# A change to a kernel

A Trainium2 kernel in raw Bass. Each change is traced through the code before it is run; then its result is given, and at the end why.

## The inputs

From the reference program:

~~~python
D_MODEL = 1024
BATCH = 1
SEQ = 256
DEPTH = 1
CHUNK = 64
N_META = 16
HEAD_DIM = 64
Q_BLOCK = 128
POOL_WINDOWS = (2, 4, 8, 16)
N_POOL_GROUPS = 4
POOL_WIDTH = D_MODEL // 4
POOL_GROUP = POOL_WIDTH // N_POOL_GROUPS
FOX_HEADS = (3 * D_MODEL // 8) // HEAD_DIM
FOX_WIDTH = FOX_HEADS * HEAD_DIM
SB_HEADS = (3 * D_MODEL // 8) // HEAD_DIM
SB_WIDTH = SB_HEADS * HEAD_DIM
MIX_WIDTH = POOL_WIDTH + FOX_WIDTH + SB_WIDTH
IN_WIDTH = POOL_WIDTH + 3 * FOX_WIDTH + FOX_HEADS + 3 * SB_WIDTH
IN_SPLITS = (
    POOL_WIDTH,
    POOL_WIDTH + FOX_WIDTH,
    POOL_WIDTH + 2 * FOX_WIDTH,
    POOL_WIDTH + 3 * FOX_WIDTH,
    POOL_WIDTH + 3 * FOX_WIDTH + FOX_HEADS,
    POOL_WIDTH + 3 * FOX_WIDTH + FOX_HEADS + SB_WIDTH,
    POOL_WIDTH + 3 * FOX_WIDTH + FOX_HEADS + 2 * SB_WIDTH,
)
D_FF = ((8 * D_MODEL // 3 + 255) // 256) * 256
EPS = 1e-6
DEPTH_2 = 2
D_FF_2 = 4 * D_MODEL
CONV_CH = D_MODEL // 2
CONV_WIDTH = 31
ATTN_HEAD_DIM = 64
MOBA_BLOCK = 256
def setup_inputs(seed=0):
    out = dict(first_inputs(seed))
    for name, value in second_inputs(seed + 1).items():
        if name != "x":
            out[name + "_2"] = value
    return out
def setup_inputs(seed=0):
    import zlib
    import numpy as np
    out = dict(_drawn_inputs(seed))
    spreads = {}
    factors = {'mix_norm_2': 2.914,
     'ab_ln_g_2': 13.902,
     'ab_ln_b_2': 29.233,
     'c_conv_b_2': 22.279,
     'c_b_r_2': 64.0,
     'c_b_i_2': 28.981,
     'mlp_norm_2': 5.035}
    for name, (base, spread) in spreads.items():
        noise = np.random.default_rng([zlib.crc32(name.encode()), seed]).standard_normal(out[name].shape)
        drawn = base * np.exp(spread * noise) if base else spread * noise
        out[name] = __import__('jax').numpy.asarray(drawn.astype(out[name].dtype))
    for name, factor in factors.items():
        out[name] = (out[name] * factor).astype(out[name].dtype)
    return out
~~~

## The kernel

This version passes the check below. Parts that the changes do not touch are left out, as marked.

~~~python
from contextlib import ExitStack
import concourse.bass as bass
from concourse import mybir
F32 = mybir.dt.float32
F32R = mybir.dt.float32r
ALU = mybir.AluOpType
ACT = mybir.ActivationFunctionType
AX = mybir.AxisListType.X
P = 128
DM = 1024
KC = DM // P
SEQ = 256
NMETA = 16
# ... lines 14 to 17 left out
HD = 64
# ... lines 19 to 23 left out
CONV_C = 4
# ... lines 25 to 28 left out
LRU_C = 8.0
FF1 = 2816 // P
FF2 = 4096 // P
R = 4
LOOKAHEAD = R - 1
FINAL_D = 5
FINAL_PAIRS = 3
# ... lines 36 to 39 left out
MLP1 = OUT1 + KC
IN2 = MLP1 + 3 * FF1
MLP2 = IN2 + 20 + KC
IN3 = MLP2 + 2 * FF2
# ... lines 44 to 49 stand in the diff
    return QSCALE if QF <= d < KF or QS <= d < KS else 1.0
def in1_lo(d):
    return NMETA if QF < d < KF or QS <= d < KS else 0
IN1_ORDER = (QF, KF, VF, QF + 1, KF + 1, VF + 1, QF + 2, KF + 2, VF + 2, PU, PU + 1, QS, KS, KS + 1, VS, QS + 1, KS + 2,
# ... lines 54 to 64 left out
OUT2 = IN2 + 20
PAIR_CHUNK = (0, 1, 2, 7)
CONV_CHUNK = 3
# ... lines 68 to 77 stand in the diff
E_IN2 = E_MLP1 + 2 * FF1
E_MLP2 = E_IN2 + 20
E_IN3 = E_MLP2 + FF2
E_MLP3 = E_IN3 + 16
(ACC_OUT1, ACC_MLP1, ACC_OUT2, ACC_MLP2, ACC_OUT3, ACC_MLP3) = range(6)
(A_NORM1, A_MIX1, A_NORM2, A_MIX0, A_CAT2, A_MLP0, A_MIXC, A_LRU, A_MLPC) = range(9)
# ... lines 84 to 91 stand in the diff
       ("c_conv_w_2", LRU_T * KC), ("ab_conv_w_2", CONV_T * CONV_C))
COL = {name: sum(n for _, n in PAR[:i]) for i, (name, _) in enumerate(PAR)}
PAR_N = sum(n for _, n in PAR)
G_PROD = PAR_N
GAIN = {N_NORM1: COL["norm1"], N_NORM2: COL["norm2"], N_MIX0: G_PROD, N_MLP0: COL["mlp_norm_2"],
        N_MIXC: COL["mix_norm_2"] + KC, N_MLPC: COL["mlp_norm_2"] + KC, N_FINAL: COL["final_norm_2"]}
# ... lines 98 to 101 left out
FOX_S, MOBA_S = FOX_HEADS, MOBA_HEADS
FOX_U, MOBA_U = 2 * FOX_S, 2 * MOBA_S
FL_P = HD + FOX_HEADS
# ... lines 105 to 108 left out
def build(nc, slabs, xT, par_in, fbias_in, poolw_in, gatew_in, convw_in, out):
    with ExitStack() as ctx:
        def sb(name, shape, dt=F32):
            return ctx.enter_context(nc.sbuf_tensor(name, shape, dt))
        def sem(name):
            return ctx.enter_context(nc.semaphore(name))
        bank = [ctx.enter_context(nc.psum_tensor(f"bank{i}", [P, 512], F32)) for i in range(8)]
        gemm_bank = bank[0:2]
        acc_bank = bank[2:6]
        stat_bank = bank[6]
        aux_bank = bank[7]
        def half(b, j):
            return b[:, SEQ * (j % 2):SEQ * (j % 2) + SEQ]
        def slot_bank(u):
            return acc_bank[3] if u % 2 else gemm_bank[0]
        def col_bank(i):
            return aux_bank if i == 2 else gemm_bank[i % 2]
# ... lines 126 to 129 left out
        wlo = sb("wlo", [P, R, KC, P], F32R)
        h = sb("h", [P, KC, T1])
        af = sb("af", [P, KC, SEQ])
# ... lines 133 to 139 stand in the diff
        proj = sb("proj", [P, 20, T1])
        hidhi = sb("hidhi", [P, 4, SEQ], F32R)
        hidlo = sb("hidlo", [P, 4, SEQ], F32R)
        tri_r = sb("tri_r", [P, P], F32R)
        ones_r = sb("ones_r", [P, P], F32R)
        par = sb("par", [P, PAR_N + KC])
        fbias = sb("fbias", [FL_P, 1])
        poolw = sb("poolw", [P, 2, HD])
        ident = sb("ident", [P, P])
        ones = sb("ones", [P, P])
        block64 = sb("block64", [P, P])
        eps = sb("eps", [P, 1])
        eps2 = sb("eps2", [P, 1])
# ... lines 153 to 167 left out
        t8 = sb("t8", [P, KC, SEQ])
        cv = t8[:, 0:CONV_C, :]
# ... lines 170 to 192 left out
        lam = sb("lam", [P, 4, KC])
        raw_loaded = [sem(f"raw_loaded{s}") for s in range(R)]
        piece_loaded = [[sem(f"piece_loaded{b}_{i}") for i in range(PIECES)] for b in range(2)]
        piece_hi, piece_lo = sem("piece_hi"), sem("piece_lo")
        hi_done, lo_done, slab_used = sem("hi_done"), sem("lo_done"), sem("slab_used")
        gemm_evac, acc_ready, prod_ready = sem("gemm_evac"), sem("acc_ready"), sem("prod_ready")
        x_loaded = [sem(f"x_loaded{i}") for i in range(KC // 2)]
        par_loaded, small_loaded = sem("par_loaded"), sem("small_loaded")
        consts, gprod = sem("consts"), sem("gprod")
        h_ready, h_final = sem("h_ready"), sem("h_final")
        sq_ready, sum_ready, stat_ready, rstd_ready = sem("sq_ready"), sem("sum_ready"), sem("stat_ready"), sem("rstd_ready")
        plain_sq, plain_sum, plain_stat = sem("plain_sq"), sem("plain_sum"), sem("plain_stat")
        af_ready, ahi_ready, alo_ready = sem("af_ready"), sem("ahi_ready"), sem("alo_ready")
        act_hid, hid_hi, hid_lo = sem("act_hid"), sem("hid_hi"), sem("hid_lo")
        fl_x, fl_ln, cum_ready, cum_t = sem("fl_x"), sem("fl_ln"), sem("cum_ready"), sem("cum_t")
        vT, v_ready = sem("vT"), sem("v_ready")
        s_ready, s_biased, m_ready, p_ready = sem("s_ready"), sem("s_biased"), sem("m_ready"), sem("p_ready")
        p_normed, pT, pT_copied, o_ready = sem("p_normed"), sem("pT"), sem("pT_copied"), sem("o_ready")
        o_copied = sem("o_copied")
        fox_T, fox_T_copied = sem("fox_T"), sem("fox_T_copied")
        z_ready, z_masked, z_ln, l_ready, r_ready = (sem("z_ready"), sem("z_masked"), sem("z_ln"), sem("l_ready"),
                                                     sem("r_ready"))
        sb_ones, sb_hi, sb_lo, sb_sq = sem("sb_ones"), sem("sb_hi"), sem("sb_lo"), sem("sb_sq")
        sb_stat, sb_std = sem("sb_stat"), sem("sb_std")
        r_masked, w_ready, sbo_ready, sbo_copied = sem("r_masked"), sem("w_ready"), sem("sbo_ready"), sem("sbo_copied")
        pool_d, pool_mixed = sem("pool_d"), sem("pool_mixed")
        hsq, hstat, hstd = sem("hsq"), sem("hstat"), sem("hstd")
# ... lines 220 to 231 stand in the diff
        gatew = vtok[:, :, :].rearrange("p a b -> p (a b)")[:, 0:2 * DM].rearrange("p (g c t) -> p g c t", g=2, c=KC)
        flat = proj[:, :, :].rearrange("p c t -> p (c t)")
        sb_bank = (aux_bank, gemm_bank[1])
# ... lines 235 to 266 left out
        def _(pool):
            n = [0]
            def step(ins):
                n[0] += 1
                ins.then_inc(pool_chain, 1)
                pool.wait_ge(pool_chain, n[0])
            def select(buf, op, fill, base, pattern, cm):
                pool.affine_select(out=buf, in_=buf, compare_op=op, fill=fill, base=base,
                                   pattern=pattern, channel_multiplier=cm).then_inc(consts, 1)
            def pair_sums(i, lo=NMETA, n=KC // 2):
                for j in range(n):
# ... lines 278 to 294 stand in the diff
            pair_sums(N_NORM1, 0)
            step(pool.memset(ident[:, :], 0.0))
            select(ident[:, :], ALU.not_equal, 1.0, 0, [[-1, P]], 1)
            step(pool.memset(nsel[:, :, :], 0.0))
            step(pool.affine_select(out=nsel[:, :, :], in_=nsel[:, :, :], compare_op=ALU.not_equal, fill=-1.0, base=0,
# ... lines 300 to 315 left out
            step(pool.memset(zpad[:, :, CONV_T - 1 + SEQ:], 0.0))
            pool.memset(zpad[:, :, 0:CONV_T - 1], 0.0).then_inc(consts, 1)
            pool.wait_ge(gemm_evac, E_IN1 + 2 + IN1_ORDER.index(PU + 1))
            u_ = proj[:, PU:PU + 2, :]
            step(pool.tensor_tensor(win[:, :, 1:], u_[:, :, 1:], u_[:, :, 0:T1 - 1], ALU.add))
# ... lines 321 to 331 stand in the diff
                pool.tensor_tensor(zpad[:, k, CONV_T - 1:CONV_T - 1 + SEQ], proj[:, k, NMETA:], sq[:, k, NMETA:], ALU.mult)\
                    .then_inc(z_pad, 1)
                if i == 0:
# ... lines 335 to 340 left out
            pool.wait_ge(conv, CONV_C - 1)
# ... lines 342 to 344 left out
            pool.tensor_tensor(sq[:, 4, NMETA:], sq[:, 5, NMETA:], cv[:, 0, :], ALU.add).then_inc(ln_sum, 1)
            pool.wait_ge(ln_sq, 2)
            step(pool.tensor_tensor(sq[:, 6, NMETA:], sq[:, 0, NMETA:], sq[:, 1, NMETA:], ALU.add))
            pool.wait_ge(ln_sq, 3)
            step(pool.tensor_tensor(sq[:, 5, NMETA:], sq[:, 6, NMETA:], sq[:, 2, NMETA:], ALU.add))
            pool.wait_ge(ln_sq, 4)
            pool.tensor_tensor(sq[:, 6, NMETA:], sq[:, 5, NMETA:], sq[:, 3, NMETA:], ALU.add).then_inc(ln_sum, 1)
# ... lines 352 to 366 stand in the diff
            chain = [0]
            def link(ins):
                chain[0] += 1
                ins.then_inc(act_chain, 1)
                act.wait_ge(act_chain, chain[0])
# ... lines 372 to 379 stand in the diff
                    act.wait_ge(slab_used, n + R * q - R + 1)
                act.activation(whi[:, n % R, :, :], raw[:, n % R, :, :], ACT.Copy).then_inc(hi_done, 1)
            def split_ahead(n, q=0):
                if n not in EARLY and n + LOOKAHEAD < NSLABS:
                    split(n + LOOKAHEAD, q)
# ... lines 385 to 389 left out
            def residual_squares(i, j):
                if i == N_MIX0:
                    for k in (j, j + 1):
                        act.activation(sq[:, k, NMETA:], h[:, k, NMETA:], ACT.Square, scale=gg[:, k:k + 1]).then_inc(sq_ready, 1)
                else:
                    act.activation(sq[:, j:j + 2, NMETA:], h[:, j:j + 2, NMETA:], ACT.Square).then_inc(sq_ready, 2)
            def residual_hi(i, lo=NMETA):
                for k in range(KC):
                    act.wait_ge(h_ready, KC * (i - 1) + k + 1)
# ... lines 399 to 405 stand in the diff
            def squares(lo=NMETA):
                for k in range(0, KC, 2):
# ... lines 408 to 413 stand in the diff
            def norm_factor(i, src, lo=NMETA):
                act.wait_ge(stat_ready, i + 1)
                inverse_root(rstd[:, lo:], std[:, lo:], src, DM).then_inc(rstd_ready, 1)
            def operand_hi(s, f, k):
                act.wait_ge(af_ready, KC * f + k + 1)
                act.activation(row_operand(s, k)[0], af[:, k, :], ACT.Copy).then_inc(ahi_ready, 1)
            def values(i, dst, bank):
                act.wait_ge(vT, i + 1)
                act.activation(vtok[:, 0:2, dst:dst + P], bank[:, 0:2 * P].rearrange("p (a b) -> p a b", a=2), ACT.Copy)
                act.activation(vtok[0:NMETA, 2, dst:dst + P], bank[0:NMETA, 2 * P:3 * P], ACT.Copy).then_inc(v_ready, 1)
# ... lines 424 to 452 left out
            for i in range(PIECES):
                act.wait_ge(x_loaded[i], 16)
                for k in (2 * i, 2 * i + 1):
                    g = GAIN[N_NORM1] + k
                    act.activation(ahi[:, k, :], h[:, k, :], ACT.Copy, scale=par[:, g:g + 1]).then_inc(ahi_ready, 1)
                for b in range(2):
# ... lines 459 to 464 stand in the diff
            act.wait_ge(consts, 3)
            norm_factor(N_NORM1, stat_bank[:, 0:T1], 0)
            for n in range(IN1, IN1 + FOX_READY + 1):
                split_ahead(n)
                if n == IN1 + 2:
# ... lines 470 to 472 left out
                    act.activation(lf[:, 3, :], lf[:, 2, :], ACT.Ln, bias=1.0).then_inc(fl_ln, 1)
# ... lines 474 to 479 left out
            act.activation(ones_r[:, :], ones[:, :], ACT.Copy).then_inc(sb_ones, 1)
            values(0, 0, acc_bank[2])
            values(1, P, acc_bank[3])
            for u in range(ROW1_SLOT + KC):
# ... lines 484 to 492 left out
                if u in SB_COPY:
# ... lines 494 to 497 left out
                    act.activation(sq[:, 3 + p, NMETA:], y[:, 5 + p, :], ACT.Square).then_inc(sb_sq, 1)
                if u in FOX_COPY:
                    p = FOX_COPY[u]
                    act.wait_ge(o_ready, 2 * p + 2)
                    act.activation(y[:, 2 + p, :], half(stat_bank, p), ACT.Copy).then_inc(o_copied, 1)
                    act.wait_ge(o_copied, p + 1)
                    act.activation(sq[:, p, NMETA:], y[:, 2 + p, :], ACT.Square).then_inc(hsq, 1)
# ... lines 505 to 513 left out
                if u in FOX_STAT:
                    p = FOX_STAT[u]
                    act.wait_ge(hstat, p + 1)
                    inverse_root(sq[:, p, NMETA:], sq[:, p, NMETA:], half(stat_bank, p), HD).then_inc(hstd, 1)
# ... lines 518 to 527 left out
                if u in SB_STAT:
                    p = SB_STAT[u]
                    act.wait_ge(sb_stat, p + 1)
                    inverse_root(sq[:, 3 + p, NMETA:], sq[:, 3 + p, NMETA:], sbs_bank[p], HD).then_inc(sb_std, 1)
                if u in SB_LN:
# ... lines 533 to 538 left out
                    act.activation(sbt, sbt, ACT.Ln, bias=1.0).then_inc(z_ln, 1)
# ... lines 540 to 544 left out
            def swiglu(f, n, q=0, row=True):
                split_ahead(n, 3 * q)
                act.wait_ge(gemm_evac, E_MLP1 + 2 * f + 1 + 8 * q)
                act.activation(hid[:, f % 2, :], hidg[:, f % 2, :], ACT.Silu).then_inc(act_hid, 1)
# ... lines 549 to 560 left out
            swiglu(FF1 - 2, IN2 - 7, row=False)
            swiglu(FF1 - 1, IN2 - 5)
            split_ahead(IN2 - 2)
# ... lines 564 to 573 stand in the diff
                    k = GLU_ORDER[i // 2]
                    act.wait_ge(gemm_evac, E_IN2 + i + 1)
                    act.activation(sq[:, k, NMETA:], proj[:, 4 + k, NMETA:], ACT.Sigmoid).then_inc(glu, 1)
            exp_ln_tables()
            act.wait_ge(plain_stat, 1)
            act.wait_ge(rstd_ready, RS0[N_MIX0] + 1)
            inverse_root(r1[:, :], std[:, NMETA:], half(stat_bank, 1), DM).then_inc(rstd_ready, 1)
            n = IN2 + len(IN2_FIRST)
            for u in range(MOBA_U + 3):
# ... lines 583 to 598 left out
                if u >= 6 and u % 4 == 2:
                    pair = u // 4 - 1
                    act.wait_ge(o_ready, FOX_S + 2 * pair + 2)
                    act.activation(af[:, PAIR_CHUNK[pair], :], aux_bank[:, 0:SEQ], ACT.Copy).then_inc(af_ready, 1)
                if 2 <= u <= 2 * CONV_C - 2 and u % 2 == 0:
                    i = u // 2
                    act.wait_ge(conv_summed, i)
                    act.activation(cv[:, GLU_ORDER[i], :], half(acc_bank[3], i), ACT.Copy).then_inc(conv, 1)
                if u == LN_MEAN_STEP:
                    for k in range(CONV_C):
                        act.wait_ge(ln_dev, k + 1)
                        act.activation(sq[:, k, NMETA:], cv[:, k, :], ACT.Square).then_inc(ln_sq, 1)
# ... lines 611 to 622 stand in the diff
                operand_hi(A_CAT2, F_CAT2, i)
                split_ahead(OUT2 + i)
            exp_ln_tables()
            link(act.activation(lam[:, 0, :], par[:, COL["c_lambda_2"]:COL["c_lambda_2"] + KC], ACT.Abs))
            link(act.activation(lam[:, 1, :], lam[:, 0, :], ACT.Exp, scale=-1.0))
            act.activation(lam[:, 2, :], lam[:, 1, :], ACT.Ln, bias=1.0).then_inc(lam_ln, 1)
# ... lines 629 to 654 left out
            def gates(k):
                act.wait_ge(lru_sum, k + 1)
                for g, (dst, name) in enumerate(((sq[:, k, NMETA:], "c_b_r_2"), (y[:, k, :], "c_b_i_2"))):
                    b = COL[name] + k
                    act.activation(dst, half(acc_bank[k % 4], g), ACT.Sigmoid, bias=par[:, b:b + 1]).then_inc(lru_gate, 1)
# ... lines 660 to 666 stand in the diff
            for i in range(2 * KC):
                if IN3 + i < OUT3 - 1:
                    split_ahead(IN3 + i)
                if i < KC:
                    w, b = COL["c_conv_w_2"] + KC * (LRU_T - 1) + i, COL["c_conv_b_2"] + i
                    act.wait_ge(gemm_evac, E_IN3 + i + 1)
                    act.activation(af[:, i, :], proj[:, 8 + i, NMETA:], ACT.Identity, scale=par[:, w:w + 1],
                                   bias=par[:, b:b + 1]).then_inc(tap0, 1)
                if 2 <= i < KC + 2:
                    gates(i - 2)
                if i == 10:
                    for j in range(KC):
                        act.activation(proj[:, 8 + j, NMETA:], sq[:, j, NMETA:], ACT.Exp, scale=lam[:, 3, j:j + 1])\
# ... lines 680 to 694 stand in the diff
            split_ahead(MLP3 - 1)
            exp_ln_tables()
            residual_hi(N_MLPC)
            split_early(MLP3)
            norm_factor(N_MLPC, stat_bank[:, 0:SEQ])
            squared_relu_mlp(MLP3, E_MLP3)
            residual_hi(N_FINAL)
            for k in range(FINAL_D, KC):
                g = GAIN[N_FINAL] + k
                act.activation(af[:, k, :], h[:, k, NMETA:], ACT.Copy, scale=par[:, g:g + 1]).then_inc(scaled, 1)
            norm_factor(N_FINAL, stat_bank[:, 0:SEQ])
        @block.vector
        def _(dve):
# ... lines 708 to 711 left out
                dve.wait_ge(dve_chain, chain[0])
            def split(n, q=0):
                dve.wait_ge(hi_done, n + 1 + R * q)
# ... lines 715 to 724 stand in the diff
            def operand_lo(s, k):
                dve.wait_ge(ahi_ready, KC * s + k + 1)
                hi, lo = row_operand(s, k)
                dve.tensor_tensor(lo, af[:, k, :], hi.bitcast(F32), ALU.subtract).then_inc(alo_ready, 1)
            def residual_lo(i, s, k, lo=NMETA):
                g = GAIN[i] + k
                dve.wait_ge(ahi_ready, KC * s + k + 1)
                dve.scalar_tensor_tensor(alo[:, k, lo:], h[:, k, lo:], par[:, g:g + 1], ahi[:, k, lo:].bitcast(F32),
                                         ALU.mult, ALU.subtract).then_inc(alo_ready, 1)
# ... lines 734 to 744 left out
            def take(n, src, d, scale=1.0, lo=NMETA, ahead=True):
                dve.wait_ge(slab_used, n + 1)
                dve.scalar_tensor_tensor(proj[:, d, lo:], src[:, lo:T1], scale, rstd[:, lo:],
                                         ALU.mult, ALU.mult).then_inc(gemm_evac, 1)
                if ahead:
                    split_ahead(n)
# ... lines 751 to 761 left out
            def normalized(s, s0, keys):
# ... lines 763 to 765 left out
                for hd in range(2):
                    pr = prob[:, 2 * (s % 2) + hd, 0:n]
                    dve.tensor_scalar(pr, pr, rinv[:, u + hd:u + hd + 1], None, ALU.mult).then_inc(p_normed, 1)
# ... lines 769 to 771 left out
                        maxima(u // 2, s0, keys, biased)
                    else:
                        normalized(u // 2, s0, keys)
# ... lines 775 to 780 stand in the diff
                    if i < PIECES - 1:
                        dve.wait_ge(piece_hi, 2 * i + b + 1)
                    else:
# ... lines 784 to 791 left out
            dve.wait_ge(rstd_ready, RS0[N_NORM1] + 1)
            dve.wait_ge(small_loaded, 32)
            dve.wait_ge(slab_used, IN1 + 1)
            dve.tensor_tensor(lf[:, 4, :], gemm_bank[0][0:FL_P, 0:T1], rstd[0:FL_P, :], ALU.mult).then_inc(gemm_evac, 1)
            dve.wait_ge(gemm_evac, E_IN1 + 1)
            dve.tensor_scalar(lf[:, 0, :], lf[:, 4, :], fbias[:, 0:1], None, ALU.add).then_inc(fl_x, 1)
            split_ahead(IN1)
            for n in range(IN1 + 1, IN1 + FOX_READY + 1):
                d = IN1_ORDER[n - IN1 - 1]
                take(n, in1_bank(n - IN1), d, in1_scale(d), in1_lo(d))
                if n == IN1 + 5:
# ... lines 803 to 805 left out
                    dve.tensor_tensor_scan(cum[:, :], lf[:, 1, :], zero6[:, :], 0.0, ALU.add, ALU.add).then_inc(cum_ready, 1)
# ... lines 807 to 812 left out
            dve.tensor_scalar(cumT[:, :], aux_bank[:, 0:2 * FOX_HEADS], 1.0, None, ALU.mult).then_inc(cum_t, 1)
            dve.wait_ge(cum_t, 2)
            def head_norm(k):
                g = COL["fox_out_gain"] + k
                dve.scalar_tensor_tensor(af[:, 2 + k, :], y[:, 2 + k, :], par[:, g:g + 1], sq[:, k, NMETA:],
                                         ALU.mult, ALU.mult).then_inc(af_ready, 1)
            for u in range(ROW1_SLOT + KC):
# ... lines 820 to 837 left out
                if u in SB_SP:
# ... lines 839 to 842 left out
                    dve.scalar_tensor_tensor(sbs, sbz[p % 2], 0.0, sbt, ALU.max, ALU.add).then_inc(l_ready, 1)
# ... lines 844 to 856 left out
                if u == 7:
                    dve.wait_ge(pool_mixed, 1)
                    for c in range(2):
                        g = COL["pool_scale"] + c
                        dve.tensor_scalar(af[:, c, :], half(aux_bank, c), par[:, g:g + 1], None, ALU.mult).then_inc(af_ready, 1)
# ... lines 862 to 877 left out
            dve.wait_ge(rstd_ready, RS0[N_NORM2] + 1)
            def swiglu(f, n, q=0, row=True):
                dve.wait_ge(slab_used, n + 1 + 12 * q)
                src = aux_bank if f == 1 else gemm_bank[0]
                dve.tensor_tensor(hidg[:, f % 2, :], src[:, NMETA:T1], rstd[:, NMETA:], ALU.mult).then_inc(gemm_evac, 1)
                split_ahead(n, 3 * q)
                dve.wait_ge(slab_used, n + 2 + 12 * q)
                dve.tensor_tensor(hidu[:, f % 2, :], gemm_bank[1][:, NMETA:T1], rstd[:, NMETA:], ALU.mult).then_inc(gemm_evac, 1)
                dve.wait_ge(gemm_evac, E_MLP1 + 2 * f + 2 + 8 * q)
                dve.wait_ge(act_hid, f + 1 + 4 * q)
                dve.tensor_tensor(hid2[:, f % 2, :], hidu[:, f % 2, :], hid[:, f % 2, :], ALU.mult).then_inc(prod_ready, 1)
# ... lines 889 to 907 left out
            dve.wait_ge(rstd_ready, RS0[N_MIX0] + 1)
            def final_residual(k):
                if k == 0:
                    dve.wait_ge(rstd_ready, RS0[N_MIX0] + 2)
                g = COL["final_norm"] + k
                dve.scalar_tensor_tensor(h[:, k, NMETA:], h[:, k, NMETA:], par[:, g:g + 1], r1[:, :],
                                         ALU.mult, ALU.mult).then_inc(h_final, 1)
# ... lines 915 to 933 left out
            def alibi_bias(s, hd, dst):
                t, n = s % 2, MOBA_N[s % 2]
                slope = 2.0 ** (-8.0 * (2 * (s // 2) + hd + 1) / MOBA_HEADS)
                return dve.scalar_tensor_tensor(dst, dist[:, t, 0:n], -slope, gemm_bank[hd][:, 0:n],
                                                ALU.mult, ALU.add)
            n = IN2 + len(IN2_FIRST)
            for u in range(MOBA_U + 3):
                if u == max(IN2_STEP) + 1:
# ... lines 942 to 948 stand in the diff
                if u in IN2_STEP:
                    c = IN2_STEP[u]
                    take(n, acc_bank[n % 2], c, QSCALE if 8 <= c < 12 else 1.0, ahead=n < OUT2 - 1)
                    n += 1
                if u in OUT2_STEP:
                    split_ahead(n)
                    n += 1
                if u in CAT2_STEP and u > max(IN2_STEP) + 1:
# ... lines 957 to 962 stand in the diff
                    dve.wait_ge(ln_mean, 1)
                    dve.wait_ge(conv_taps, 1)
                    for k in range(CONV_C):
                        dve.scalar_tensor_tensor(cv[:, k, :], half(acc_bank[3], 0), -1.0 / (CONV_C * P), cv[:, k, :],
                                                 ALU.mult, ALU.add).then_inc(ln_dev, 1)
# ... lines 968 to 973 stand in the diff
            def squared_relu(f, n, e0, m0, q=0, row=True):
                dve.wait_ge(slab_used, n + 1 + 4 * q)
                dve.scalar_tensor_tensor(hid[:, f % 2, :], col_bank(f)[:, NMETA:T1], 0.0, rstd[:, NMETA:],
                                         ALU.max, ALU.mult).then_inc(gemm_evac, 1)
                split_ahead(n, q)
                dve.wait_ge(gemm_evac, e0 + f + 1 + 2 * q)
                dve.tensor_tensor(hid2[:, f % 2, :], hid[:, f % 2, :], hid[:, f % 2, :], ALU.mult).then_inc(prod_ready, 1)
# ... lines 981 to 987 left out
            def squared_relu_mlp(base, e0, m0):
# ... lines 989 to 996 left out
                squared_relu(FF2 - 1, base + 2 * FF2 - 4, e0, m0)
                split_ahead(base + 2 * FF2 - 2)
            squared_relu_mlp(MLP2, E_MLP2, FF1)
            link(dve.memset(proj[:, 8:16, NMETA - LRU_T + 1:NMETA], 0.0))
            dve.wait_ge(lam_ln, 1)
# ... lines 1002 to 1023 stand in the diff
                if 1 <= i <= KC:
                    k = i - 1
                    dve.wait_ge(tap0, k + 1)
                    for t in range(LRU_T - 1):
                        w = COL["c_conv_w_2"] + KC * t + k
                        x0 = NMETA - LRU_T + 1 + t
                        ins = dve.scalar_tensor_tensor(af[:, k, :], proj[:, 8 + k, x0:x0 + SEQ], par[:, w:w + 1],
                                                       af[:, k, :], ALU.mult, ALU.add)
                        if t < LRU_T - 2:
                            link(ins)
                    ins.then_inc(af_ready, 1)
                if i == 11:
# ... lines 1036 to 1052 stand in the diff
            dve.wait_ge(rstd_ready, RS0[N_MLPC] + 1)
            squared_relu_mlp(MLP3, E_MLP3, FF1 + FF2)
            acc_add(ACC_MLP3, NSLABS - 1, N_FINAL, None)
            dve.wait_ge(h_ready, KC * (ACC_MLP3 + 1))
# ... lines 1057 to 1060 left out
            dve.wait_ge(rstd_ready, RS0[N_FINAL] + 1)
            dve.wait_ge(scaled, KC - FINAL_D)
            for k in range(0, KC, 2):
                dve.tensor_tensor(y[:, k:k + 2, :], af[:, k:k + 2, :],
                                  rstd[:, NMETA:].rearrange("p (a t) -> p a t", a=1).broadcast_to((P, 2, SEQ)),
                                  ALU.mult).then_inc(fin_ready, 1)
        @block.tensor
        def _(pe):
            def three(dst, n, j, xh, xl, start=False, stop=False):
                hi, lo = whi[:, n % R, j, :], wlo[:, n % R, j, :]
# ... lines 1071 to 1080 left out
            def first_columns(n, s, lo=NMETA):
                if n > IN1:
                    slab_ready(n + 1)
                for k in range(KC):
# ... lines 1085 to 1090 left out
                    for b in range(2):
                        dst, slot = gemm_bank[b][:, lo:T1], (n + b) % R
# ... lines 1093 to 1095 left out
                for k in range(KC):
                    pe.wait_ge(alo_ready, KC * s + k + 1)
                    for b in range(2):
                        dst, slot = gemm_bank[b][:, lo:T1], (n + b) % R
# ... lines 1100 to 1116 left out
            def last_rows(f, n, m):
                pe.wait_ge(hid_lo, m + 2)
                slab_ready(n + 1)
                for j in range(KC):
                    dst = half(acc_bank[j // 2], j)
# ... lines 1122 to 1126 left out
            def stats(i, lo=NMETA):
                dst = half(stat_bank, 0) if lo else stat_bank[:, 0:T1]
                if i == N_FINAL:
                    for j in range(FINAL_PAIRS):
                        pe.wait_ge(sum_ready, SUM0[i] + j + 1)
                        pe.matmul(dst, ones[:, :], sq[:, 2 * j, lo:], start=(j == 0), stop=False)
                    for k in range(2 * FINAL_PAIRS, KC):
                        pe.wait_ge(sq_ready, KC * i + k + 1)
# ... lines 1135 to 1144 stand in the diff
                pe.matmul(half(stat_bank, 1), ones[:, :], t8[:, 0, :], start=True, stop=True).then_inc(plain_stat, 1)
            def values(c, bank):
                for j, m in enumerate(FOX_TILES[1]):
                    ins = pe.transpose(bank[0:m, P * j:P * j + P], proj[:, c, P * j:P * j + m], ident[:, :])
# ... lines 1149 to 1218 left out
            def sb_scores(p):
                if p == 0:
                    pe.wait_ge(af_ready, KC * F_MIX1 + 2)
# ... lines 1222 to 1261 left out
            for u in range(ROW1_SLOT + KC):
# ... lines 1263 to 1275 left out
                if u == 7:
                    pe.wait_ge(pool_d, 2)
                    pe.wait_ge(small_loaded, 32)
# ... lines 1279 to 1299 left out
                if u in FOX_STAT:
                    p = FOX_STAT[u]
                    pe.wait_ge(hsq, p + 1)
                    pe.matmul(half(stat_bank, p), block64[:, :], sq[:, p, NMETA:], start=True, stop=True).then_inc(hstat, 1)
                if u in SB_STAT:
# ... lines 1305 to 1308 left out
                    pe.matmul(sbs_bank[p], block64[:, :], sq[:, 3 + p, NMETA:], start=True, stop=True).then_inc(sb_stat, 1)
# ... lines 1310 to 1357 left out
            def moba_bank(pair):
                pe.wait_ge(v_ready, 7 + pair)
                if pair >= 1:
                    pe.wait_ge(af_ready, KC * F_CAT2 + pair)
            def conv_half(i, part):
                k = GLU_ORDER[i]
                if part == 0:
                    pe.wait_ge(convw_loaded, 16 * CONV_C)
# ... lines 1366 to 1375 left out
            for u in range(MOBA_U + 3):
# ... lines 1377 to 1380 left out
                if u % 2 == 0:
                    if s < MOBA_S:
                        pair_scores(s, FOX_S, 8, 12, NMETA, MOBA_N, gemm_bank)
                    if s == 1:
                        pe.wait_ge(rstd_ready, RS0[N_MIX0] + 2)
# ... lines 1386 to 1410 left out
                if u == LN_MEAN_STEP:
                    pe.wait_ge(ln_sum, 1)
                    pe.matmul(half(acc_bank[3], 0), ones[:, :], sq[:, 4, NMETA:], start=True, stop=True).then_inc(ln_mean, 1)
                if u == LN_VAR_STEP:
                    pe.wait_ge(ln_sum, 2)
                    pe.matmul(half(acc_bank[3], 1), ones[:, :], sq[:, 6, NMETA:], start=True, stop=True).then_inc(ln_var, 1)
# ... lines 1417 to 1440 left out
            for i in range(2, 2 * KC):
# ... lines 1442 to 1445 left out
                if k < KC:
                    if k == 0:
                        pe.wait_ge(gatew_loaded, 32)
                    pe.wait_ge(af_ready, KC * F_CONV + k + 1)
                    if k >= 4:
                        pe.wait_ge(lru_gate, 2 * (k - 3))
                    for g in range(2):
                        ins = pe.matmul(half(acc_bank[k % 4], g), gatew[:, g, k, :], af[:, k, :], start=True, stop=True)
                    ins.then_inc(lru_sum, 1)
            pe.wait_ge(lru_gate, 2 * KC)
# ... lines 1456 to 1521 left out
~~~

## The check

Each version is built for the chip and then run in the instruction-level simulator with its race detector on. The run must end, and the outputs must be finite and agree with the reference within bounds. A version can fail by a data race, a semaphore race, a deadlock, NaN or inf, wrong values, a read of memory that it has not written, or a refusal by the build. The simulator fills memory that was never written with NaN and refuses most reads of bytes that still belong to an earlier tile. The race detector takes semaphore waits and drains, with what follows from them, as order. Queue order serves between TensorE's matmuls and transposes, except in the row-tile case below; on another engine it does not order a compute instruction's write after an earlier compute instruction's read, whatever the distance. It also counts as data races, when nothing orders them, two engines on one PSUM bank and 32-partition quadrant, reads included; two matmuls from different row tiles of one tiling mode into one bank and quadrant; and two Pool instructions in which different Q7 cores both read or both write the same 16 partitions, the cores being counted from each operand's start partition. A wait on an engine's compute instruction covers its earlier compute instructions. Most reads of SBUF or PSUM bytes last written under another tensor's name are refused, padding included.

## Change 1, to the kernel above

~~~diff
--- before.py
+++ after.py
@@ -44,6 +44,7 @@
 OUT3 = IN3 + 16
 MLP3 = OUT3 + KC
 NSLABS = MLP3 + 2 * FF2
+LATE_LO = (MLP1 - 1, MLP2 - 1, MLP3 - 1)
 EARLY = tuple(n + i for n in (IN1, MLP1, IN2, MLP2, IN3, MLP3) for i in range(2)) + (IN2 - 1, IN3 - 1)
 QF, KF, VF, PU, QS, KS, VS = 0, 3, 6, 9, 11, 14, 17
 def in1_scale(d):
@@ -68,10 +69,10 @@
 CAT2_STEP = {12: 0, 13: 1, 15: 2, 16: 3, 17: 4}
 OUT2_STEP = {13: 0, 14: 1, 16: 2, 17: 3, 18: 4}
 OUT2_ORDER = (4, 5, 6, 0, 1, 2, 3, 7)
-LN_MEAN_STEP, LN_VAR_STEP = 8, 10
+LN_MEAN_STEP, LN_VAR_STEP, LN_NORM_STEP, SILU_STEP = 9, 11, 13, 15
 PLAIN_COLUMN = 4
-FINAL_RESIDUAL = {10: (0, 1, 2, 3), 11: (4, 5), 12: (6, 7)}
-SQUARES_BEHIND = {1: (0,), 3: (2,), 7: (4, 6)}
+FINAL_RESIDUAL, RESIDUAL_ROW = {11: (0, 1)}, {5: (2, 3), 6: (4, 5), 7: (6, 7)}
+SQUARES_ROWS, SQUARES_CHUNKS = {1: (0,), 3: (2,), 7: (4, 6)}, {1: (0,), 3: (2,), 5: (4,), 7: (6,)}
 IN3_ORDER = tuple(range(8, 16)) + tuple(range(8))
 E_IN1 = 0
 E_MLP1 = E_IN1 + 21
@@ -84,8 +85,8 @@
 (F_MIX1, F_CAT2, F_CONV, F_LRU) = range(4)
 (N_NORM1, N_NORM2, N_MIX0, N_MLP0, N_MIXC, N_MLPC, N_FINAL) = range(7)
 RS0 = (0, 1, 2, 4, 5, 6, 7)
-SUM_PARTS = (KC // 2, 2, 1, 2, 1, 2, FINAL_PAIRS)
-SUM0 = (0, KC // 2, KC // 2 + 1, KC // 2 + 2, KC // 2 + 3, KC // 2 + 4, KC // 2 + 5)
+SUMS = ((0, 2, 4, 6), (0, 2, 4, 6), (0, 6), (0, 2, 4, 6), (0, 6), (0, 2, 4, 6))
+SUM0 = (0, 4, 8, 10, 14, 16, 20)
 PAR = (("norm1", KC), ("norm2", KC), ("final_norm", KC), ("mix_norm_2", 2 * KC), ("mlp_norm_2", 2 * KC),
        ("final_norm_2", KC), ("c_conv_b_2", KC), ("c_b_r_2", KC), ("c_b_i_2", KC), ("c_lambda_2", KC),
        ("pool_scale", 2), ("fox_out_gain", 3), ("sb_out_gain", 3), ("ab_ln_g_2", CONV_C), ("ab_ln_b_2", CONV_C),
@@ -133,7 +134,7 @@
         ahi = sb("ahi", [P, KC, T1], F32R)
         alo = sb("alo", [P, KC, T1], F32R)
         sq = sb("sq", [P, KC, T1])
-        gg = sb("gg", [P, KC])
+        gg, half_gb = sb("gg", [P, KC]), sb("half_gb", [P, 2 * CONV_C])
         std = sb("std", [P, T1])
         rstd = sb("rstd", [P, T1])
         r1, ln_r = sb("r1", [P, SEQ]), sb("ln_r", [P, SEQ])
@@ -220,12 +221,12 @@
         glu, z_pad, convw_loaded = sem("glu"), sem("z_pad"), sem("convw_loaded")
         z_shifted = [sem(f"z_shifted{i}") for i in range(CONV_C)]
         conv_summed, conv, conv_taps = sem("conv_summed"), sem("conv"), sem("conv_taps")
-        ln_sum = sem("ln_sum")
+        ln_sum, ln_half = sem("ln_sum"), sem("ln_half")
         ln_mean, ln_dev, ln_sq, ln_var = sem("ln_mean"), sem("ln_dev"), sem("ln_sq"), sem("ln_var")
         ln_std, ln_norm = sem("ln_std"), sem("ln_norm")
         gatew_loaded = sem("gatew_loaded")
         lam_ln, lam_ready, tap0 = sem("lam_ln"), sem("lam_ready"), sem("tap0")
-        lru_sum, lru_gate, lru_exp, lru_aa, lru_m2 = sem("lru_sum"), sem("lru_gate"), sem("lru_exp"), sem("lru_aa"), sem("lru_m2")
+        lru_sum, lru_gate, lru_exp, lru_tanh, lru_y = sem("lru_sum"), sem("lru_gate"), sem("lru_exp"), sem("lru_tanh"), sem("lru_y")
         lru_root, lru_gelu, lru_ix, pad0 = sem("lru_root"), sem("lru_gelu"), sem("lru_ix"), sem("pad0")
         dve_chain, act_chain, pool_chain = sem("dve_chain"), sem("act_chain"), sem("pool_chain")
         scaled, fin_ready, stored = sem("scaled"), sem("fin_ready"), sem("stored")
@@ -278,17 +279,18 @@
                     pool.wait_ge(sq_ready, KC * i + 2 * j + 2)
                     a = sq[:, 2 * j, lo:]
                     pool.tensor_tensor(a, a, sq[:, 2 * j + 1, lo:], ALU.add).then_inc(sum_ready, 1)
-            def sums(buf, ready, base, done, parts):
-                for j in range(2, KC, 2):
-                    pool.wait_ge(ready, base + j + 2)
-                    ins = pool.tensor_tensor(buf(0, 2), buf(0, 2), buf(j, j + 2), ALU.add)
-                    if j < KC - 2 or parts == 1:
-                        step(ins)
-                if parts == 1:
-                    ins = pool.tensor_tensor(buf(0, 1), buf(0, 1), buf(1, 2), ALU.add)
-                ins.then_inc(done, 1)
-            def norm_sums(i):
-                sums(lambda a, b: sq[:, a:b, NMETA:], sq_ready, KC * i, sum_ready, SUM_PARTS[i])
+            def add_chunk(i, a, b, done=None):
+                pool.wait_ge(sq_ready, KC * i + b + 1)
+                ins = pool.tensor_tensor(sq[:, a, NMETA:], sq[:, a, NMETA:], sq[:, b, NMETA:], ALU.add)
+                if done:
+                    ins.then_inc(done, 1)
+                else:
+                    step(ins)
+            def six_and_two(i):
+                for a, b in ((0, 1), (2, 3), (0, 2), (4, 5)):
+                    add_chunk(i, a, b)
+                add_chunk(i, 0, 4, sum_ready)
+                add_chunk(i, 6, 7, sum_ready)
             pool.memset(ones[:, :], 1.0).then_inc(consts, 1)
             pool.memset(eps[:, :], EPS).then_inc(consts, 1)
             pool.memset(eps2[:, :], EPS * EPS).then_inc(consts, 1)
@@ -321,11 +323,14 @@
             step(pool.tensor_tensor(win2[:, :, 3:], win[:, :, 3:], win[:, :, 1:T1 - 2], ALU.add))
             step(pool.tensor_tensor(win[:, 1, 7:], win2[:, 1, 7:], win2[:, 1, 3:T1 - 4], ALU.add))
             pool.tensor_tensor(win2[:, 1, 15:], win[:, 1, 15:], win[:, 1, 7:T1 - 8], ALU.add).then_inc(pool_d, 1)
-            norm_sums(N_NORM2)
+            pair_sums(N_NORM2)
             for k in range(CONV_C):
                 pool.dma_start(convw[:, k, :, :, :], convw_in[:, k, :, :, :]).then_inc(convw_loaded, 16)
-            norm_sums(N_MIX0)
-            sums(lambda a, b: t8[:, a:b, :], plain_sq, 0, plain_sum, 1)
+            six_and_two(N_MIX0)
+            for j in range(2, KC, 2):
+                pool.wait_ge(plain_sq, j + 2)
+                step(pool.tensor_tensor(t8[:, 0:2, :], t8[:, 0:2, :], t8[:, j:j + 2, :], ALU.add))
+            pool.tensor_tensor(t8[:, 0, :], t8[:, 0, :], t8[:, 1, :], ALU.add).then_inc(plain_sum, 1)
             for i in range(CONV_C):
                 k = GLU_ORDER[i]
                 pool.wait_ge(glu, i + 1)
@@ -352,15 +357,12 @@
             pool.wait_ge(o_ready, FOX_S + MOBA_S)
             for g in range(2):
                 pool.dma_start(gatew[:, g, :, :], gatew_in[g]).then_inc(gatew_loaded, 16)
-            norm_sums(N_MLP0)
-            norm_sums(N_MIXC)
+            pair_sums(N_MLP0)
+            six_and_two(N_MIXC)
             for j in range(KC):
                 pool.wait_ge(lru_gate, 2 * j + 2)
                 pool.tensor_tensor(y[:, j, :], y[:, j, :], af[:, j, :], ALU.mult).then_inc(lru_ix, 1)
-            for j in range(KC):
-                pool.wait_ge(lru_exp, j + 1)
-                pool.tensor_tensor(sq[:, j, NMETA:], proj[:, 8 + j, NMETA:], proj[:, 8 + j, NMETA:], ALU.mult).then_inc(lru_aa, 1)
-            norm_sums(N_MLPC)
+            pair_sums(N_MLPC)
             pair_sums(N_FINAL, n=FINAL_PAIRS)
         @block.scalar
         def _(act):
@@ -372,8 +374,6 @@
             act.dma_start(par[:, 0:PAR_N], par_in).then_inc(par_loaded, 16)
             for c in range(2, KC, 2):
                 act.dma_start(h[:, c:c + 2, :], xT[:, c:c + 2, :]).then_inc(x_loaded[c // 2], 16)
-            act.dma_start(fbias[:, :], fbias_in).then_inc(small_loaded, 16)
-            act.dma_start(poolw[:, :, :], poolw_in).then_inc(small_loaded, 16)
             def split(n, q=0):
                 act.wait_ge(raw_loaded[n % R], 16 * (n // R + (1 if n % R >= 2 else 0) + q))
                 if n >= R:
@@ -399,7 +399,7 @@
                     if i < N_FINAL:
                         g = GAIN[i] + k
                         act.activation(ahi[:, k, lo:], h[:, k, lo:], ACT.Copy, scale=par[:, g:g + 1]).then_inc(ahi_ready, 1)
-                        for j in SQUARES_BEHIND.get(k, ()):
+                        for j in (SQUARES_CHUNKS if i in (N_MIX0, N_MIXC) else SQUARES_ROWS).get(k, ()):
                             residual_squares(i, j)
                     else:
                         act.activation(sq[:, k, lo:], h[:, k, lo:], ACT.Square).then_inc(sq_ready, 1)
@@ -408,6 +408,8 @@
                     act.activation(sq[:, k:k + 2, lo:], h[:, k:k + 2, lo:], ACT.Square).then_inc(sq_ready, 2)
             def exp_ln_tables():
                 act.add_instruction(mybir.InstLoadActFuncSet(name=nc.get_next_instruction_name(), act_func_set_id=6))
+            def exp_tanh_tables():
+                act.add_instruction(mybir.InstLoadActFuncSet(name=nc.get_next_instruction_name(), act_func_set_id=0))
             def inverse_root(dst, tmp, src, n, least=eps):
                 link(act.activation(tmp, src, ACT.Ln, bias=least[:, 0:1], scale=1.0 / n))
                 return act.activation(dst, tmp, ACT.Exp, scale=-0.5)
@@ -459,6 +461,8 @@
                     act.wait_ge(piece_loaded[b][i], 16)
                     act.activation(whi[:, b, 2 * i:2 * i + 2, :], raw[:, b, 2 * i:2 * i + 2, :], ACT.Copy)\
                        .then_inc(hi_done if i == PIECES - 1 else piece_hi, 1)
+            act.dma_start(fbias[:, :], fbias_in).then_inc(small_loaded, 16)
+            act.dma_start(poolw[:, :, :], poolw_in).then_inc(small_loaded, 16)
             split(2)
             squares(0)
             split_early(IN1)
@@ -564,10 +568,10 @@
             exp_ln_tables()
             residual_hi(N_MIX0)
             split_early(IN2)
+            act.wait_ge(stat_ready, N_MIX0 + 1)
+            inverse_root(rstd[:, NMETA:], std[:, NMETA:], half(stat_bank, 0), DM, eps2).then_inc(rstd_ready, 1)
             for k in range(0, KC, 2):
                 act.activation(t8[:, k:k + 2, :], h[:, k:k + 2, NMETA:], ACT.Square).then_inc(plain_sq, 2)
-            act.wait_ge(stat_ready, N_MIX0 + 1)
-            inverse_root(rstd[:, NMETA:], std[:, NMETA:], half(stat_bank, 0), DM, eps2).then_inc(rstd_ready, 1)
             for i in range(len(IN2_FIRST)):
                 split_ahead(IN2 + i)
                 if i in (1, 3, 5, 7):
@@ -611,12 +615,14 @@
                 if u == LN_VAR_STEP:
                     act.wait_ge(ln_var, 1)
                     inverse_root(ln_r[:, :], std[:, NMETA:], half(acc_bank[3], 1), CONV_C * P).then_inc(ln_std, 1)
-                if u == MOBA_U:
+                if u == LN_NORM_STEP:
+                    exp_tanh_tables()
                     for k in range(CONV_C):
-                        g, b = COL["ab_ln_g_2"] + k, COL["ab_ln_b_2"] + k
                         act.wait_ge(ln_norm, k + 1)
-                        act.activation(af[:, CONV_CHUNK + k, :], cv[:, k, :], ACT.Silu, scale=par[:, g:g + 1], bias=par[:, b:b + 1])\
-                            .then_inc(af_ready, 1)
+                        act.activation(sq[:, k, NMETA:], cv[:, k, :], ACT.Tanh, scale=half_gb[:, k:k + 1],
+                                       bias=half_gb[:, CONV_C + k:CONV_C + k + 1])
+                        act.activation(af[:, CONV_CHUNK + k, :], cv[:, k, :], ACT.Identity, scale=half_gb[:, k:k + 1],
+                                       bias=half_gb[:, CONV_C + k:CONV_C + k + 1]).then_inc(ln_half, 1)
                 if u in CAT2_STEP and u > max(IN2_STEP) + 1:
                     operand_hi(A_CAT2, F_CAT2, CAT2_STEP[u])
             for i in range(max(CAT2_STEP.values()) + 1, KC):
@@ -660,7 +666,7 @@
                 if k == 0:
                     act.wait_ge(lam_ready, 1)
                 act.wait_ge(lru_gate, 2 * k + 1)
-                act.activation(t8[:, k, :], sq[:, k, NMETA:], ACT.Tanh, scale=lam[:, 3, k:k + 1])
+                act.activation(t8[:, k, :], sq[:, k, NMETA:], ACT.Tanh, scale=lam[:, 0, k:k + 1]).then_inc(lru_tanh, 1)
             def gelus(j0, j1):
                 act.wait_ge(gemm_evac, E_IN3 + KC + j1)
                 act.activation(proj[:, j0:j1, NMETA:], proj[:, j0:j1, NMETA:], ACT.Gelu_apprx_tanh).then_inc(lru_gelu, j1 - j0)
@@ -680,15 +686,19 @@
                            .then_inc(lru_exp, 1)
                 if i in (11, 12):
                     j = 4 * (i - 11)
-                    act.wait_ge(lru_m2, j + 4)
-                    act.activation(sq[:, j:j + 4, NMETA:], sq[:, j:j + 4, NMETA:], ACT.Sqrt, scale=-1.0)\
+                    act.wait_ge(lru_tanh, j + 4)
+                    act.wait_ge(lru_exp, j + 4)
+                    act.activation(sq[:, j:j + 4, NMETA:], t8[:, j:j + 4, :], ACT.Sqrt, scale=-1.0)\
                        .then_inc(lru_root, 4)
+                if i == 14:
+                    operand_hi(A_LRU, F_LRU, 0)
                 if i in (13, 14):
                     gelus(3 * (i - 13), 3 * (i - 12))
             for j in range(KC):
                 if j == 2:
                     act.wait_ge(slab_used, OUT3)
-                operand_hi(A_LRU, F_LRU, j)
+                if j >= 1:
+                    operand_hi(A_LRU, F_LRU, j)
                 split_ahead(OUT3 + j - 1)
                 if j == 1:
                     gelus(6, KC)
@@ -715,10 +725,10 @@
                 dve.tensor_tensor(wlo[:, n % R, :, :], raw[:, n % R, :, :], whi[:, n % R, :, :].bitcast(F32),
                                   ALU.subtract).then_inc(lo_done, 1)
             def split_ahead(n, q=0):
-                if n not in EARLY and n + LOOKAHEAD < NSLABS:
+                if n not in EARLY + LATE_LO and n + LOOKAHEAD < NSLABS:
                     split(n + LOOKAHEAD, q)
             def split_early(n):
-                if n - 1 in EARLY:
+                if n - 1 in EARLY + LATE_LO:
                     split(n - 1 + LOOKAHEAD)
                 split(n + LOOKAHEAD)
                 split(n + 1 + LOOKAHEAD)
@@ -775,6 +785,9 @@
             dve.wait_ge(par_loaded, 16)
             g0, g1 = COL["final_norm"], COL["mix_norm_2"]
             dve.tensor_tensor(par[:, G_PROD:G_PROD + KC], par[:, g0:g0 + KC], par[:, g1:g1 + KC], ALU.mult).then_inc(gprod, 1)
+            g0 = COL["ab_ln_g_2"]
+            dve.tensor_scalar(half_gb[:, :], par[:, g0:g0 + 2 * CONV_C], 0.5, None, ALU.mult)
+            g0 = COL["final_norm"]
             dve.tensor_tensor(gg[:, :], par[:, g0:g0 + KC], par[:, g0:g0 + KC], ALU.mult).then_inc(gprod, 1)
             for i in range(PIECES):
                 for b in range(2):
@@ -942,7 +955,7 @@
                     operand_lo(A_CAT2, CAT2_STEP[u])
                     split_ahead(OUT2 - 1)
                 softmax_slot(u, MOBA_S, FOX_S, MOBA_N, alibi_bias)
-                if u == LN_VAR_STEP + 1:
+                if u == LN_NORM_STEP:
                     dve.wait_ge(ln_std, 1)
                     for k in range(CONV_C):
                         dve.tensor_tensor(cv[:, k, :], cv[:, k, :], ln_r[:, :], ALU.mult).then_inc(ln_norm, 1)
@@ -957,6 +970,12 @@
                     operand_lo(A_CAT2, CAT2_STEP[u])
                 if u < len(TAPS_SLOT):
                     tap = taps(tap, TAPS_SLOT[u])
+                if u == SILU_STEP:
+                    dve.wait_ge(af_ready, KC * F_CAT2 + 3)
+                    for k in range(CONV_C):
+                        dve.wait_ge(ln_half, k + 1)
+                        c = af[:, CONV_CHUNK + k, :]
+                        dve.scalar_tensor_tensor(c, sq[:, k, NMETA:], 1.0, c, ALU.add, ALU.mult).then_inc(af_ready, 1)
                 for k in FINAL_RESIDUAL.get(u, ()):
                     final_residual(k)
                 if u == LN_MEAN_STEP:
@@ -968,6 +987,8 @@
             for i in range(max(CAT2_STEP.values()) + 1, KC):
                 operand_lo(A_CAT2, i)
                 split_ahead(OUT2 + i)
+                for k in RESIDUAL_ROW[i]:
+                    final_residual(k)
             acc_add(ACC_OUT2, MLP2 - 1, N_MLP0, A_MLP0)
             split_early(MLP2)
             dve.wait_ge(rstd_ready, RS0[N_MLP0] + 1)
@@ -1002,22 +1023,31 @@
             c = COL["c_lambda_2"]
             link(dve.tensor_scalar(lam[:, 0, :], par[:, c:c + KC], -1.0, 0.0, ALU.mult, ALU.max))
             link(dve.tensor_tensor(lam[:, 1, :], lam[:, 0, :], lam[:, 2, :], ALU.add))
+            dve.tensor_scalar(lam[:, 0, :], lam[:, 1, :], -0.5 * LRU_C, None, ALU.mult)
             dve.tensor_scalar(lam[:, 3, :], lam[:, 1, :], -LRU_C, None, ALU.mult).then_inc(lam_ready, 1)
             acc_add(ACC_MLP2, IN3 - 1, N_MIXC, A_MIXC)
             split_early(IN3)
             dve.wait_ge(rstd_ready, RS0[N_MIXC] + 1)
             def decay_steps(js):
                 for j in js:
-                    dve.wait_ge(lru_aa, j + 1)
-                    dve.scalar_tensor_tensor(sq[:, j, NMETA:], sq[:, j, NMETA:], 1.0, t8[:, j, :], ALU.add, ALU.mult)\
-                       .then_inc(lru_m2, 1)
+                    dve.wait_ge(lru_exp, j + 1)
+                    dve.wait_ge(lru_ix, j + 1)
+                    dve.scalar_tensor_tensor(y[:, j, :], proj[:, 8 + j, NMETA:], 1.0, y[:, j, :], ALU.add, ALU.mult).then_inc(lru_y, 1)
             def recur(j):
                 dve.wait_ge(lru_root, j + 1)
-                dve.wait_ge(lru_ix, j + 1)
+                dve.wait_ge(lru_y, j + 1)
                 link(dve.tensor_tensor(y[:, j, :], y[:, j, :], sq[:, j, NMETA:], ALU.mult))
                 link(dve.tensor_tensor_scan(t8[:, j, :], proj[:, 8 + j, NMETA:], y[:, j, :], 0.0, ALU.mult, ALU.add))
+            def gated_output(j):
+                dve.wait_ge(lru_gelu, j + 1)
+                dve.tensor_tensor(af[:, j, :], t8[:, j, :], proj[:, j, NMETA:], ALU.mult).then_inc(af_ready, 1)
             for i, c in enumerate(IN3_ORDER):
-                take(IN3 + i, col_bank(i), c, ahead=IN3 + i < OUT3 - 1 and i != 10)
+                if i >= 14:
+                    gated_output(i - 14)
+                take(IN3 + i, col_bank(i), c, ahead=IN3 + i < OUT3 - 1 and i not in (10, 14))
+                if i == 14:
+                    operand_lo(A_LRU, 0)
+                    split_ahead(IN3 + i)
                 if i == 10:
                     decay_steps(range(4))
                     split_ahead(IN3 + i)
@@ -1036,17 +1066,16 @@
                     decay_steps(range(4, KC))
                 if i in (12, 13):
                     recur(i - 12)
-            def gated_output(j):
-                dve.wait_ge(lru_gelu, j + 1)
-                dve.tensor_tensor(af[:, j, :], t8[:, j, :], proj[:, j, NMETA:], ALU.mult).then_inc(af_ready, 1)
-            gated_output(0)
             for j in range(KC):
-                operand_lo(A_LRU, j)
-                if j + 1 < KC:
+                if j >= 1:
+                    operand_lo(A_LRU, j)
+                if j >= 1 and j + 1 < KC:
                     gated_output(j + 1)
-                split_ahead(OUT3 + j - 1)
+                if j >= 1:
+                    split_ahead(OUT3 + j - 2)
                 if j + 2 < KC:
                     recur(j + 2)
+            split_ahead(MLP3 - 2)
             split_ahead(MLP3 - 1)
             acc_add(ACC_OUT3, MLP3 - 1, N_MLPC, A_MLPC)
             split_early(MLP3)
@@ -1135,10 +1164,9 @@
                         ins = pe.matmul(dst, ones[:, :], sq[:, k, lo:], start=False, stop=(k == KC - 1))
                     ins.then_inc(stat_ready, 1)
                     return
-                parts = SUM_PARTS[i]
-                for j in range(parts):
-                    pe.wait_ge(sum_ready, SUM0[i] + (j if i == N_NORM1 else 0) + 1)
-                    ins = pe.matmul(dst, ones[:, :], sq[:, 2 * j if i == N_NORM1 else j, lo:], start=(j == 0), stop=(j == parts - 1))
+                for j, k in enumerate(SUMS[i]):
+                    pe.wait_ge(sum_ready, SUM0[i] + j + 1)
+                    ins = pe.matmul(dst, ones[:, :], sq[:, k, lo:], start=(j == 0), stop=(j == len(SUMS[i]) - 1))
                 ins.then_inc(stat_ready, 1)
             def plain_stats():
                 pe.wait_ge(plain_sum, 1)
~~~

### Trace

1. The diff by hunk.
 - `LATE_LO` holds MLP1-1, MLP2-1 and MLP3-1.
 - LN steps move to 9, 11, 13, 15. `FINAL_RESIDUAL` shrinks, with `RESIDUAL_ROW` for 5 to 7. Two square schedules replace one.
 - `SUMS`/`SUM0` replace `SUM_PARTS`. New tensor `half_gb` is [P, 8] fp32. Semaphores `ln_half`, `lru_tanh`, `lru_y` come in; `lru_aa`, `lru_m2` go.
 - Pool: `pair_sums` or `six_and_two` per norm, t8 sums inlined, the a*a loop removed.
 - ScalarE: small DMAs later, rstd before the plain squares, Tanh plus Identity for Silu, Sqrt read from t8, `operand_hi(A_LRU, F_LRU, 0)` at i=14.
 - VectorE: late lo splits, `half_gb`, the Silu product, `lam[:, 0]`, a new decay form, earlier gated outputs.
 - TensorE: stats loop over `SUMS`.

2. Sum counts. Pool increments `sum_ready` 4, 4, 2, 4, 2, 4, 3 times, so the prefixes are 0, 4, 8, 10, 14, 16, 20, equal to `SUM0`. `six_and_two` makes 0+1, 2+3, 0+2, 4+5 through `step`, then 0+4 with the first increment and 6+7 with the second. TensorE reads chunks 0 and 6, so all eight are counted once. Waits reach at most KC*i+8, which four calls of `residual_squares` supply at k=1, 3, 5, 7, or at 1, 3, 7, 7. The operands of these Pool sums all start at partition 0, so the cores do not cross.

3. Plain norm. Does TensorE's write of `half(stat_bank, 1)` meet ScalarE's read of half 0? The Ln reading half 0 is inside `link`, which waits for completion, and the plain squares are issued after it. `plain_sum` therefore follows that read. The t8 loop steps j=2, 4, 6, then adds chunk 1 to chunk 0: complete, and no cycle, since `stat_ready` does not need t8.

4. `half_gb`. VectorE writes it after `par_loaded` with no increment. `ab_ln_g_2` and `ab_ln_b_2` are adjacent in `PAR`, so 8 columns cover both. ScalarE reads it at u=13 behind `act.wait_ge(ln_norm, k + 1)`, a later VectorE increment that covers the write.

5. Silu algebra. Identity gives c = (g*x+b)/2 and Tanh gives tanh(c). `(sq + 1) * c` is z*sigmoid(z) for z=2c. The Tanh carries no increment, but the Identity after it increments `ln_half`, and VectorE waits for k+1. Is `sq[0..3]` free at u=13? Pool's reads precede `ln_sum` 2, TensorE's `ln_var` follows, and ScalarE waited on `ln_var` at u=11. The explicit load takes set 0; the Trainium skill (ScalarE: Activation LUTs) puts exp and tanh together in `exp_and_others`, though it gives no set number. Ln is not used again before `exp_ln_tables()` in the printed lines.

6. `af_ready` now has two writers in F_CAT2. ScalarE adds pairs 0, 1, 2 at u=6, 10, 14. VectorE waits for KC*F_CAT2+3 at u=15 and then adds four, reaching 7. ScalarE's pair 3 comes at u=18. Could it land before VectorE's sixth or seventh? It waits for all of `o_ready` for this phase. With MOBA_S=8 (four pairs), slot 7 has its scores at u=14, and its output needs `p_normed`. If the left-out `softmax_slot` normalizes slot 7 at u=16 or later, that follows u=15's products in VectorE's queue, and the wait covers them. Its exact step is left out, but the printed `normalized(u // 2, ...)` allows none after u=15, so this stays open.

7. Deadlock around u=13 to 17. ScalarE u=13 waits for `ln_norm`, which VectorE gives before its own `operand_lo(A_CAT2, 1)`; ScalarE's `operand_hi` comes after its tanh block, so the waits chain forward. At u=15 VectorE's `operand_lo` of chunk 2 needs `af_ready`+3 from ScalarE u=14. At u=16 ScalarE needs +4, from VectorE u=15. No loop.

8. Bank 3. At u=9 VectorE reads half 0; the u=11 TensorE write of half 1 follows `ln_dev`, `ln_sq`, `ln_sum`. OUT2 begins at u=13 and needs operand 0, whose hi part ScalarE makes at u=12 after the u=11 read, so that read is ordered too. The residuals for chunks 0 to 7 each appear once (11: 0,1; then three pairs) before `acc_add(ACC_OUT2, ...)`.

9. LRU algebra. With log a = -8*s*r, t = tanh(log a / 2), 1-a² = -t(1+a)². `lam[:, 0]` is -0.5*LRU_C times `lam[:, 1]`, and `lru_y` multiplies by (a+1) before the root. Correct. `lam[:, 0]` is rewritten after a linked read and before `lam_ready`.

10. LRU order. Sqrt overwrites sq[j:j+4] after `lru_tanh` j+4 and `lru_exp` j+4, the two readers of sq. `decay_steps` waits for `lru_exp` (proj) and `lru_ix` (Pool's y). `recur` waits for `lru_y` and `lru_root`; the scan overwrites t8 only after the Sqrt read it. Removing Pool's a*a loop leaves no waiter on `lru_aa` or `lru_m2` in the printed lines.

11. Gated outputs. At i=14 `gated_output(0)` needs `lru_gelu` 1 (ScalarE i=13, evac 11, take 10) and recur(0) at i=12. It overwrites af[0], whose Pool reader is covered by `lru_ix` and whose TensorE reader by `lru_gate` before that. ScalarE i=14 then makes hi 0, VectorE lo 0. Outputs 0 and 1 in the loop, 2 to 7 at j=1 to 6: each once, in order.

12. Does that early operand overwrite ahi while columns IN3+14 and 15 still stream it? Formerly `af_ready` came after take 15, hence after slab OUT3-1. Now chunk 0 and chunk 1 can precede it. `row_operand` is left out. The line `if j == 2: act.wait_ge(slab_used, OUT3)` places a guard just before chunk 2, which fits chunks 0 and 1 living outside ahi, for instance in `hidhi`, whose MLP2 readers are long finished. This stays the open point.

13. Splits. VectorE: i=14 handles OUT3+1, j=1 OUT3+2, up to j=7 OUT3+8, then MLP3-2 gives MLP3+1; MLP3-1 is skipped and done in `split_early` as MLP3+2. Each once. ScalarE's j split waits for rows up to j-2, whose lo parts VectorE made at j-2 or before, so no cycle. LATE_LO delays only MLP+2, needed after the first two columns.

14. Small DMAs: VectorE and TensorE still wait for 32, and ScalarE reaches the issue after loads that do not depend on either.

15. Forecast: no printed line gives a failure. The riskiest access is the early chunk 0 operand write, closed only by the j == 2 guard's implication; next is the two-writer `af_ready`, which `dve.wait_ge(af_ready, KC * F_CAT2 + 3)` closes only against pairs 0 to 2. If it fails, a data race is the likeliest form. A pass is expected.

Verdict before the run: it passes the check (chance of passing: 77 in 100).

### Result

The version failed with a data race.

~~~text
RaceCondition: Single-core race (core 0)
READ(h) without proper synchronization with prior op WRITE(h) which is DVE instruction #501, but this READ is only synchronized with DVE instructions through #500.
Prior Instruction I-2544 : DVE TensorScalarPtr out=[dt.float32@h_set+1648:[[2176, 128], [1, 256]]] in=[dt.float32@h_set+1648:[[2176, 128], [1, 256]], dt.float32@par_set+22:[[276, 128], [1, 1]], dt.float32@r1_set:[[256, 128], [1, 256]]] op0=AluOpType.mult reverse0=False op1=AluOpType.mult reverse1=False apply_transpose=False is_tensor_scalar_addr=False is_scalar_tensor_tensor=True is_tensor_tensor_scan=False negate_second_output=False  update:S[h_final]++1
Current Instruction I-2559 : DVE TensorTensor wait:S[slab_used]>=123 out=[dt.float32@h_set+1648:[[2176, 128], [1, 256]]] in=[dt.float32@bank5_set:[[512, 128], [1, 256]], dt.float32@h_set+1648:[[2176, 128], [1, 256]]] op=AluOpType.add  update:S[h_ready]++1
~~~

## Trying a fix

The first instruction, I-2544, is `final_residual(6)`: h offset 1648 is 6*272+16, and par column 22 is `final_norm`+6. The second, I-2559, adds half 0 of bank5 (`acc_bank[3]`) to that chunk inside `acc_add(ACC_OUT2, ...)`. Its wait, `slab_used` 123, covers the OUT2 matmuls. In the i=7 pass, `operand_lo(A_CAT2, 7)` precedes the residuals and `LATE_LO` drops the split of MLP2-1. The last DVE work those matmuls need is therefore likely that operand, #500. `RESIDUAL_ROW` 7: (6, 7) puts both writes behind it, so chunk 7 has the same gap. DVE program order does not order the read. The repair must supply completion of the last two residuals, chunks 6 and 7. One wait for `h_final` at KC before `acc_add` does so and keeps the new schedule.

~~~diff
--- before.py
+++ after.py
@@ -990,4 +990,5 @@
                 for k in RESIDUAL_ROW[i]:
                     final_residual(k)
+            dve.wait_ge(h_final, KC)
             acc_add(ACC_OUT2, MLP2 - 1, N_MLP0, A_MLP0)
             split_early(MLP2)
~~~

Chunks 0 to 7 each increment `h_final` once, 2 at u=11 and 6 in the three later passes, so KC is reached exactly and orders both late writes before the adds. All increments precede the wait on DVE, so no new cycle arises. What remains is a fault behind this one: the early LRU operand at i=14, whose `row_operand` is left out, or the two writers of `af_ready`. A pass is more likely than not. Chance of passing: 83 in 100.

The patched version passed the check.

The pass confirms that completion of the residuals was the missing order and that the eight increments reach KC; the patched version was not run on a chip. The patch cures the fault and keeps the new schedule, though the adds of chunks 0 to 5 now also wait for the last two residuals. Placing the `final_residual` loop before `operand_lo(A_CAT2, i)` would be another place. That the matmuls need this operand rests on left-out lines, as the try marks by "likely".

## Why change 1 failed

The deciding rule comes from the check and the message: program order on VectorE does not order a read after a write; a semaphore wait or a drain must. A wait on a later VectorE compute instruction also covers the earlier compute instructions. Before the change, all eight residuals were issued by u=12, ahead of the last `operand_lo` increments that TensorE awaits.

On a chip, the Trainium skill's VectorE page does report stale same-engine reads without a semaphore, but also that one intervening VectorE operation removed them in the measured cases. The residual of chunk 7 lies between, so harm is unlikely; not run.

The trace in hindsight. Step 8 is where it went wrong: "each appear once (11: 0,1; then three pairs) before `acc_add(ACC_OUT2, ...)`" counted the residuals rightly but took VectorE's program order as completion. Nothing asked which wait covered each write. Step 15 carried the miss on: its "no printed line gives a failure" passed over the late residuals, and neither access that it named as risky was the one reported.

The print was enough to raise the doubt, though the body of `acc_add` and TensorE's waits for that row are left out: no printed line waits for `h_final` between the last residuals and `acc_add`.

Step 13 counted the splits rightly. Even without `LATE_LO`, the split at i=7 would stand before the residuals, so its `lo_done` increment would not have covered them either.

Step 12 inferred the place of chunk 0's operand from the `j == 2` guard, which proves nothing by itself; the same lines stand in the patched version, which raised no race there. The same holds for the two `af_ready` writers in step 6.

To carry over. When in-place updates move later on VectorE, find for each one the wait or drain before its next reader. Check that what is waited on follows, directly or through waits on other engines, from the completion of that update or of a later VectorE compute instruction or drain. Updates placed behind the last operand that TensorE consumes lose the cover that TensorE's increments gave, and need another wait or a drain.
